# A change to a kernel

A Trainium2 kernel in raw Bass. Each change is traced through the code before it is run; then its result is given, and at the end why.

## The inputs

From the reference program:

~~~python
D_MODEL = 1024
BATCH = 1
SEQ = 256
DEPTH = 2
N_MIXERS = 2
CONV_CHANNELS = D_MODEL
CONV_WIDTH = 31
HEAD_DIM = 64
HEADS_PER_GROUP = 4
DILATION_PAIRS = ((128, 1), (512, 4), (2048, 16))
N_GROUPS = len(DILATION_PAIRS)
N_HEADS = N_GROUPS * HEADS_PER_GROUP
D_ATTN = N_HEADS * HEAD_DIM
N_BUCKETS = 32
REL_MAX_DISTANCE = 2048
D_FF = -(-8 * D_MODEL // (3 * 256)) * 256
EPS = 1e-6
N_CONV_LAYERS = (DEPTH + 1) // 2
N_ATTN_LAYERS = DEPTH // 2
NEG_INF = -1e30
N_EVEN = (DEPTH + 1) // 2
N_ODD = DEPTH // 2
A_HEADS = D_MODEL // (4 * HEAD_DIM)
B_HEADS = D_MODEL // (2 * HEAD_DIM)
IDX_HEADS = 8
IDX_DIM = 64
TOPK_MAX = 256
C_HEADS = D_MODEL // HEAD_DIM
C_KV_HEADS = C_HEADS // 4
WINDOW = 128
FFN_HIDDEN = ((8 * D_MODEL // 3 + 255) // 256) * 256
Q_BLOCK = 128
NORM_EPS = 1e-6
EVEN_COLS = sum(EVEN_SIZES)
ODD_SIZES = (C_HEADS * HEAD_DIM, C_KV_HEADS * HEAD_DIM, C_KV_HEADS * HEAD_DIM)
ODD_COLS = sum(ODD_SIZES)
_drawn_inputs = setup_inputs
def setup_inputs(seed=0):
    out = dict(first_inputs(seed))
    for name, value in second_inputs(seed + 1).items():
        if name != "x":
            out[name + "_2"] = value
    return out
def setup_inputs(seed=0):
    import zlib
    import numpy as np
    out = dict(_drawn_inputs(seed))
    spreads = {}
    factors = {'conv_b_pw1': 4.965,
     'conv_b_dw': 2.94,
     'conv_ln_b': 5.83,
     'conv_b_pw2': 3.888,
     'norm_mix_2': 3.503,
     'norm_ffn_2': 7.197,
     'qn_a_2': 8.0,
     'kn_a_2': 8.0,
     'lam_q1_2': 4.285,
     'lam_k1_2': 3.817,
     'lam_q2_2': 8.0,
     'lam_k2_2': 8.0,
     'subln_a_2': 8.0,
     'qn_b_2': 8.0,
     'kn_b_2': 8.0,
     'qn_c_2': 106.715,
     'kn_c_2': 150.932,
     'sinks_c_2': 200.0}
    for name, (base, spread) in spreads.items():
        noise = np.random.default_rng([zlib.crc32(name.encode()), seed]).standard_normal(out[name].shape)
        drawn = base * np.exp(spread * noise) if base else spread * noise
        out[name] = __import__('jax').numpy.asarray(drawn.astype(out[name].dtype))
    for name, factor in factors.items():
        out[name] = (out[name] * factor).astype(out[name].dtype)
    return out
~~~

## The kernel

This version passes the check below. Parts that the changes do not touch are left out, as marked.

~~~python
from contextlib import ExitStack
import numpy as np
import concourse.bass as bass
from concourse import mybir
F32 = mybir.dt.float32
F32R = mybir.dt.float32r
ALU = mybir.AluOpType
ACT = mybir.ActivationFunctionType
AX = mybir.AxisListType
P = 128
T = 256
D = 1024
KD = 8
KF = 22
EPS = 1e-6
UW = T + 28
TW = T + 64
# ... lines 18 to 25 left out
AACC = 5
ADA_COLS = 512
ADA_K = 2
ADA_PARTS = KD // ADA_K
N_ADA = 2 * 6 * D // ADA_COLS * ADA_PARTS
# ... lines 31 to 43 left out
DILATED = (0, 6, 2, 8, 4, 10, 1, 7, 3, 9, 5, 11, 12, 14, 16, 13, 15, 17)
# ... lines 45 to 48 left out
class Product:
    def __init__(self, name, tiles, kts, lead=0, order=None, double=(), banks=(0, 1, 2, 3, 4)):
        self.name, self.tiles, self.kts, self.double, self.banks = name, tiles, kts, double, banks
        self.order = tuple(order or range(kts))
        self.lead = lead
        self.seq = ([(n, kt) for kt in self.order for n in range(lead)]
                    + [(m, kt) for n in range(lead, tiles) if n - 1 not in double
                       for kt in self.order for m in ((n, n + 1) if n in double else (n,))])
PRODUCTS = [
    Product("pw1", 16, KD, 4), Product("pw2", 8, KD, 4),
    Product("gu0", 44, KD, 3, banks=(0, 1, 2, 3, 4, 5)), Product("dn0", 8, KF, 3, banks=(0, 1, 2, 3, 4, 5)),
    Product("mixd", 18, KD, 2, double=(12, 14, 16), banks=(0, 1, 2, 3)),
    Product("outd", 8, 6, 2, (0, 2, 4, 1, 3, 5), banks=(0, 1, 2, 3)),
    Product("gu1", 44, KD, 3, banks=(0, 1, 2, 3, 4, 5)), Product("dn1", 8, KF, 3, banks=(0, 1, 2, 3, 4, 5)),
    Product("mixe", 23, KD, 2, banks=(0, 1, 2)), Product("oute", 8, KD, 3, (0, 1, 4, 5, 2, 6, 3, 7), banks=(0, 1, 2)),
    Product("gu2", 44, KD, 3, banks=(0, 1, 2, 3, 4, 5)), Product("dn2", 8, KF, 3, banks=(0, 1, 2, 3, 4, 5)),
    Product("mixo", 12, KD, 2, banks=(0, 1, 2)), Product("outo", 8, KD, 3, banks=(0, 1, 2)),
    Product("gu3", 44, KD, 3, banks=(0, 1, 2, 3, 4, 5)), Product("dn3", 8, KF, 3, banks=(0, 1, 2, 3, 4, 5)),
]
PROD = {p.name: p for p in PRODUCTS}
def number_products():
    block = slot = mm = 0
    bank_slot, unit_mm = {}, {}
    for p in PRODUCTS:
        p.first_slot, p.block, p.slot, p.bank, p.before, p.tile_mm, p.tile_unit = slot, {}, {}, {}, {}, {}, {}
        for nt in range(p.tiles):
            n = 2 if nt in p.double else 0 if nt - 1 in p.double else 1
            p.slot[nt] = tuple(range(slot, slot + n))
            for s in p.slot[nt]:
# ... lines 78 to 80 left out
            slot += n
        p.slots = slot - p.first_slot
        p.first_block = block
        for nt, kt in p.seq:
            p.block[nt, kt] = block
            block += 1
        total = sum(q.tiles * q.kts for q in PRODUCTS)
        for nt, kt in p.seq:
            if nt - 1 in p.double:
                continue
            b = p.block[nt, kt] + (nt in p.double)
            last = b % BLK == BLK - 1 or b == total - 1
            for s in p.slot[nt]:
                if last or kt == p.order[-1]:
                    mm += 1
                if kt == p.order[-1]:
                    p.tile_mm[s] = mm
            if last:
                unit_mm[b // BLK] = mm
            if kt == p.order[-1]:
                p.tile_unit[nt] = b // BLK
    return block, slot, unit_mm
N_BLOCKS, N_SLOTS, UNIT_MM = number_products()
N_UNITS = -(-N_BLOCKS // BLK)
def first_unit(name):
    return PROD[name].first_block // BLK
def split_to(name, nt):
    return min(PROD[name].tile_unit[nt] + LOOK, N_UNITS - 1)
def low_to(name, nt):
    v = split_to(name, nt)
# ... lines 111 to 117 stand in the diff
    for name, until in ADA_UNTIL:
        a, b = first_unit(name) + LOOK, first_unit(ADA_ENDS[name]) + LOOK
        b -= {"dn2": 9}.get(name, 0)
        had = n
        for v in range(a, b):
# ... lines 123 to 127 left out
FFN_SLOTS = [(f"{a}{f}", nt) for f in range(4) for a, n in (("gu", 44), ("dn", 8)) for nt in range(n)]
def number_sums():
    at, b = {}, 0
    for name, nt in FFN_SLOTS:
        upto = low_to(name, nt - 1 if name == "dn2" and nt else nt)
        done = sum(k for v, k in ADA_AFTER.items() if v <= upto)
# ... lines 134 to 170 left out
NORM_SET = (1, 1, 0, 0, 1, 1, 0, 0)
NORM_RST = (0, 2, 3, 4, 5, 7, 8, 9)
LN_SET, YD_SET, YE_SET, YO_SET = 0, 1, 0, 1
NORM_OF = {1: "pw2", 2: "dn0", 3: "outd", 4: "dn1", 5: "oute", 6: "dn2", 7: "outo"}
HH_BEFORE = {1: "pw1", 2: "pw2", 3: "mixd", 4: "outd", 5: "mixe", 6: "gu2", 7: "mixo"}
FFN_NORM = (1, 3, 5, 7)
NORMED = {2: 6, 3: 6}
NORMED_PUT = {2: "oute", 3: "outo"}
# ... lines 179 to 186 stand in the diff
QB = ((0, 128), (128, 384))
ALLP = slice(0, P)
def rows64(h):
    return slice(64 * (h % 2), 64 * (h % 2) + 64)
def kind_e(c):
# ... lines 192 to 195 left out
    def __init__(self, cols_, kind, before=None):
        self.kind = [kind(c) for c in cols_]
        n = dict(before.total) if before else {"query": 0, "key": 0, "value": 0, "plain": 0, "norm": 0, "bank": 0}
        self.no, self.norm, self.bank = [], [], []
# ... lines 200 to 213 left out
    n, at = 0, {}
# ... lines 215 to 231 left out
class Queue:
    def __init__(self, e):
        self.e, self.had, self.n, self.own = e, {}, {}, None
    def wait_ge(self, sem, value):
        if self.had.get(sem.num, 0) < value:
            self.had[sem.num] = value
            self.e.wait_ge(sem, value)
    def then_inc(self, ins, sem, by=1):
        self.n[sem.num] = self.n.get(sem.num, 0) + by
        self.own = (sem, self.n[sem.num])
        ins.then_inc(sem, by)
    def settle(self):
        self.wait_ge(*self.own)
class Signals:
    def __init__(self, new):
        self.vec, self.vecb, self.k128 = new("vec"), new("vecb"), new("k128")
        self.xs = [new(f"xs{i}") for i in range(len(X_PARTS))]
        self.row, self.kdist, self.wq, self.koh = new("row"), new("kdist"), new("wq"), new("koh")
        self.rel, self.kmask, self.bd, self.out = new("rel"), new("kmask"), new("bd"), new("out")
        self.raw = [new(f"raw{i}") for i in range(RAW)]
        self.ara = [new(f"ara{i}") for i in range(ARAW)]
        self.uw = [new(f"uw{i}") for i in range(3)]
        self.ur = [new(f"ur{i}") for i in range(3)]
        self.tb = [new(f"tb{i}") for i in range(2)]
        self.be = [new(f"be{i}") for i in range(2)]
        self.bo = [new(f"bo{i}") for i in range(3)]
        self.hi, self.lo, self.mm, self.ev = new("hi"), new("lo"), new("mm"), new("ev")
        self.hi0, self.lo0 = new("hi0"), new("lo0")
        self.hh, self.hl = new("hh"), new("hl")
        self.sq, self.sqa, self.tot = new("sq"), new("sqa"), new("tot")
        self.sq2, self.sqa2, self.tot2 = new("sq2"), new("sqa2"), new("tot2")
        self.sd, self.rst, self.twa, self.twb, self.xf = new("sd"), new("rst"), new("twa"), new("twb"), new("xf")
        self.ada, self.asum, self.arow, self.atr = new("ada"), new("asum"), new("arow"), new("atr")
        self.amod, self.sh, self.gn, self.cond = new("amod"), new("sh"), new("gn"), new("cond")
        self.silu, self.gm, self.gh, self.gl = new("silu"), new("gm"), new("gh"), new("gl")
        self.nx, self.nhh, self.nhl = new("nx"), new("nhh"), new("nhl")
        self.eps, self.id32, self.uz, self.dg, self.sig, self.u = new("eps"), new("id32"), new("uz"), new("dg"), new("sig"), new("u")
        self.relm, self.bv, self.cvt, self.cva, self.lnp, self.lnv = (
            new("relm"), new("bv"), new("cvt"), new("cva"), new("lnp"), new("lnv"))
        self.lnt, self.lnx, self.lnq, self.lnf, self.lns, self.lnh, self.lnl = (
            new("lnt"), new("lnx"), new("lnq"), new("lnf"), new("lns"), new("lnh"), new("lnl"))
        self.colt, self.colc, self.dsc, self.dmax, self.dex = new("colt"), new("colc"), new("dsc"), new("dmax"), new("dex")
        self.dlog, self.de1, self.dsh, self.dtr, self.dpt = new("dlog"), new("de1"), new("dsh"), new("dtr"), new("dpt")
        self.dwe, self.dhh, self.dhl = new("dwe"), new("dhh"), new("dhl")
        self.qsq, self.bon, self.b5, self.qex = new("qsq"), new("bon"), new("b5"), new("qex")
        self.kr, self.qf, self.kc, self.pl, self.vb = new("kr"), new("qf"), new("kc"), new("pl"), new("vb")
        self.gqk, self.lam, self.lamx, self.iw, self.esc = new("gqk"), new("lam"), new("lamx"), new("iw"), new("esc")
        self.relu, self.sco, self.top, self.sel = new("relu"), new("sco"), new("top"), new("sel")
        self.em, self.ex, self.efa, self.esp = new("em"), new("ex"), new("efa"), new("esp")
        self.etr, self.b6, self.ewe, self.b7 = new("etr"), new("b6"), new("ewe"), new("b7")
        self.dsq, self.dno, self.dln, self.yhh, self.yhl = new("dsq"), new("dno"), new("dln"), new("yhh"), new("yhl")
        self.sk, self.osc, self.om, self.oex, self.ofa = new("sk"), new("osc"), new("om"), new("oex"), new("ofa")
        self.osp, self.otr, self.opt, self.owe, self.ohh, self.ohl = (
            new("osp"), new("otr"), new("opt"), new("owe"), new("ohh"), new("ohl"))
def program(nc, wall, ada, x_in, vec_in, wq_in, row_in, rel_in, k128, kdist, koh, kmask, kbias, scratch, uscr, out):
    with ExitStack() as ctx:
        S = Signals(lambda name: ctx.enter_context(nc.semaphore("s_" + name)))
        def sb(name, shape, dt=F32, stack=ctx):
            return stack.enter_context(nc.sbuf_tensor(name, shape, dt))
        raw = [sb(f"raw{i}", [P, BLK * P]) for i in range(RAW)]
        whi = [sb(f"whi{i}", [P, BLK * P], F32R) for i in range(RING)]
        wlo = [sb(f"wlo{i}", [P, BLK * P], F32R) for i in range(RING)]
        X = sb("X", [P, KD, T])
        sb("padh", [P, 48])
# ... lines 296 to 303 stand in the diff
        vec, row = sb("vec", [P, NVEC]), sb("row", [P, NROW])
        MOD, GM, FG, cond = sb("MOD", [P, 96]), sb("GM", [P, 4, 8]), sb("FG", [P, 8]), sb("cond", [P, 8])
        eps2, bcols = sb("eps2", [P, 2]), sb("bcols", [P, 8])
        epsb, epse = eps2[:, 0:1], eps2[:, 1:2]
        bcol = [bcols[:, i:i + 1] for i in range(8)]
        gqk, sc, rcol, lamt = sb("gqk", [P, 3]), sb("sc", [P, 8]), sb("rcol", [P, 2]), sb("lamt", [P, 2, 64])
        TMP = [sb(f"tmp{i}", [P, T]) for i in range(9)]
        TN = [sb(f"tn{i}", [P, T]) for i in range(2)]
        TS = [sb(f"ts{i}", [P, T]) for i in range(2)]
        TG, TU = TMP[0:3], TMP[3:5]
        TM, TQ, TX = TMP[0:6], TMP[6:9], TMP[5:9]
        bank = [ctx.enter_context(nc.psum_tensor(f"ps{i}", [P, 512], F32)) for i in range(8)]
        with ExitStack() as st:
            U = sb("U", [P, KD, 31 + T], F32, st)
            CV = sb("CV", [P, KD, T], F32, st)
            DG = [sb(f"DG{i}", [P, 32, 32], F32, st) for i in range(3)]
# ... lines 320 to 347 left out
        with ExitStack() as st:
            sb("padg", [P, 16], F32, st)
            GH, GL = sb("GH", [P, KF, T], F32R, st), sb("GL", [P, KF, T], F32R, st)
# ... lines 351 to 366 left out
        def slot_of(name, nt):
            return PROD[name].slot[nt][-1]
        def end_mm(name):
            return PROD[name].tile_mm[slot_of(name, PROD[name].tiles - 1 - (PROD[name].tiles - 2 in PROD[name].double))]
# ... lines 371 to 374 left out
        def norm_user(tiles, n):
            t = tiles if tiles is TE or n >= TE.total["norm"] else TE
# ... lines 377 to 381 left out
        def tensor_program():
            pe = Queue(nc.tensor)
            def product(name, hh, hl, width, ready, after=None, before=None, middle=None, later=None):
                p, tokens = PROD[name], (hh, hl, width, ready)
                for nt, kt in p.seq:
                    if nt - 1 in p.double:
                        continue
                    if before and nt == 0:
                        before(kt)
                    two = nt in p.double
                    u, c = divmod(p.block[nt, kt], BLK)
# ... lines 393 to 399 stand in the diff
                        pe.wait_ge(S.lo0, 1)
                    else:
                        pe.wait_ge(S.hi, u + 1)
                        pe.wait_ge(S.lo, u + 1)
                    for tt, s in enumerate(p.slot[nt]):
                        if kt == p.order[0] and p.before[s] is not None:
                            pe.wait_ge(S.ev, p.before[s] + 1)
                        ps = bank[p.bank[s]]
                        if two:
                            o, cols = ps[:, 0:2 * P], slice(tt * P, (tt + 1) * P)
                            mm = [(hh[:, kt, cols], wh), (hh[:, kt, cols], wl), (hl[:, kt, cols], wh)]
# ... lines 411 to 416 stand in the diff
                        if last or kt == p.order[-1]:
                            pe.then_inc(ins, S.mm)
                    if kt == p.order[-1] and after:
                        after(nt)
                    if kt == p.order[3] and middle and (nt == 0 or nt >= p.lead):
                        middle(nt)
            def total(i):
                pe.wait_ge(S.k128, 48)
# ... lines 425 to 428 left out
            def norm_ready(i):
                def ready(kt):
                    pe.wait_ge(S.hl, 8 * i + kt + 1)
                    if i >= 4:
                        pe.wait_ge(S.sh, 2 * (i - 3))
                return ready
            def sums(name, nt):
                if (name, nt) in SUM_AT:
# ... lines 437 to 440 left out
                    for i in range(4):
                        ins = pe.e.matmul(bank[6][32 * i:32 * i + 32, :], ones[:, 0:32], aacc[(4 * b + i) % AACC][:, :],
                                          start=True, stop=True)
                    pe.then_inc(ins, S.asum)
                if (name, nt) in TURN_AT:
                    pe.wait_ge(S.arow, TURN_AT[name, nt] + 1)
                    for j in range(4):
                        ins = pe.e.transpose(bank[6][:, j * P:(j + 1) * P], arow[:, j * P:(j + 1) * P], ident[:, :])
                    pe.then_inc(ins, S.atr)
            def convolution():
                def taps(j):
# ... lines 452 to 456 left out
                    for m in range(8):
                        for r in range(4):
                            ins = pe.e.matmul(bk[32 * r:32 * r + 32, 0:T], DG[j % 3][:, 8 * r + m, :],
                                              UR[j % 3][:, r, 4 * m:4 * m + T], start=(m == 0), stop=(m == 7))
                    pe.then_inc(ins, S.cvt)
# ... lines 462 to 476 left out
                product("pw1", HH[NORM_SET[0]], HL[NORM_SET[0]], T, norm_ready(0), after,
# ... lines 478 to 483 left out
                pe.wait_ge(S.ev, PROD["pw1"].first_slot + PROD["pw1"].slots)
# ... lines 485 to 495 left out
                product("pw2", HH[LN_SET], HL[LN_SET], T, lambda kt: pe.wait_ge(S.lnl, kt + 1))
            def feed_forward(f):
                i = FFN_NORM[f]
                def after(nt):
                    if nt == 0 and f not in NORMED:
                        total(i)
                    sums(f"gu{f}", nt)
                def before(kt):
# ... lines 504 to 510 stand in the diff
            def scores(bk, q, k):
                pe.e.matmul(bk[:, 0:128], q[:, 0:128], k[:, 0:128], start=True, stop=True)
                return pe.e.matmul(bk[:, 128:384], q[:, 128:256], k[:, 0:256], start=True, stop=True)
            def turn(bk, s):
                for i in range(3):
                    ins = pe.e.transpose(bk[:, i * P:(i + 1) * P], s[:, i * P:(i + 1) * P], ident[:, :])
                return ins
# ... lines 518 to 520 left out
            def dilated():
                def step(what, hs):
                    heads = (hs, hs + 4, hs + 8)
                    if what == "score":
                        for g, h in enumerate(heads):
                            n = 3 * hs + g
                            pe.wait_ge(S.ev, max(slot_of("mixd", DILATED.index(h // 2)), slot_of("mixd", DILATED.index(6 + h // 2))) + 1)
# ... lines 528 to 537 left out
                    if what == "weigh":
                        pe.wait_ge(S.dmax, 28)
                        pe.wait_ge(S.ev, PROD["mixd"].first_slot + PROD["mixd"].slots - (2 if hs < 2 else 0))
# ... lines 541 to 547 left out
                def after(nt):
                    if nt == 0:
                        total(2)
                    if nt == 11:
                        pe.wait_ge(S.rst, NORM_RST[2] + 1)
                        pe.wait_ge(S.dpt, 2)
                        for tt in range(2):
                            ins = pe.e.transpose(bank[7][:, tt * P:(tt + 1) * P], RST[NORM_RST[2] % 2][:, tt * P:(tt + 1) * P], ident[:, :])
                        pe.then_inc(ins, S.colt)
# ... lines 557 to 563 left out
                product("mixd", HH[NORM_SET[2]], HL[NORM_SET[2]], T, norm_ready(2), after)
                product("outd", HH[YD_SET], HL[YD_SET], T,
                        lambda kt: pe.wait_ge(S.dhl, 3 * (2 * (kt % 2) + 1) + kt // 2 + 1), None, before)
            def project(tiles, s):
# ... lines 568 to 573 left out
                if tiles.kind[m] == "value":
                    pe.wait_ge(S.vb, tiles.no[m] + 1)
                    for tt in range(2):
                        ins = pe.e.transpose(bank[5][:, tt * P:(tt + 1) * P], TM[m % 6][:, tt * P:(tt + 1) * P], ident[:, :])
                else:
                    pe.wait_ge(S.qsq, tiles.norm[m] + 1)
                    ins = pe.e.matmul(bank[5][:, 0:T], bones[:, :], TQ[tiles.norm[m] % 3][:, :], start=True, stop=True)
                pe.then_inc(ins, S.bon)
# ... lines 582 to 591 left out
            def even():
                def score_bank(call):
                    n = SCORES_E.index(call)
                    if n < 2:
                        pe.wait_ge(S.ev, PROD["mixe"].first_slot)
# ... lines 597 to 603 left out
                def step(what, k):
# ... lines 605 to 633 left out
                    if what == "sweigh":
                        for g in range(2):
                            pe.wait_ge(S.b6, BANK6_E["sturn", 2 * k + g])
                            ins = weigh(bank[7][rows64(g), 0:T], lambda tt: eV[:, tt, 512:576],
                                        eP[(TURNED_E["sturn", 2 * k + g] - 1) % 5])
                        pe.then_inc(ins, S.ewe)
# ... lines 640 to 643 left out
                def slot(s):
# ... lines 645 to 657 left out
                def ready(kt):
# ... lines 659 to 664 left out
            def odd():
                def step(what, hp):
                    if what == "score":
                        query_done(TO, hp)
                        key_done(TO, 8 + hp // 4)
                        for g in range(2):
                            n = 2 * hp + g
                            if n < 2:
                                pe.wait_ge(S.ev, PROD["mixo"].first_slot)
# ... lines 674 to 681 left out
                    if what == "weigh":
# ... lines 683 to 686 left out
                        for g in range(2):
                            kv = (2 * hp + g) // 4
                            ins = weigh(bank[7][rows64(g), 0:T], lambda tt: oV[:, tt, kv * 64:(kv + 1) * 64], oP[(2 * hp + g) % 8])
                        pe.then_inc(ins, S.owe)
                def slot(s):
# ... lines 692 to 699 left out
                product("outo", HH[YO_SET], HL[YO_SET], T, lambda kt: pe.wait_ge(S.ohl, kt + 1), None, lambda kt: slot(24 + kt))
# ... lines 701 to 708 left out
        def scalar_program():
            ac = Queue(nc.scalar)
            made = [0]
            def act(o, i, func, sem, **kw):
                ac.then_inc(ac.e.activation(o, i, func, **kw), sem)
            def load(o, i, sem):
                ac.then_inc(ac.e.dma_start(o, i), sem, 16)
            def highs(upto):
                for v in range(made[0], upto + 1):
                    ac.wait_ge(S.raw[v % RAW], 16 * (v // RAW + 1))
                    if v >= RING:
                        ac.wait_ge(S.mm, UNIT_MM[v - RING])
# ... lines 721 to 727 left out
            def streamed(i, nt):
                if i:
                    ac.wait_ge(S.ev, slot_of(NORM_OF[i], nt) + 1)
                else:
                    ac.wait_ge(S.xs[min(nt // 2, len(X_PARTS) - 1)], 16)
            def norm_high(i, nt):
                streamed(i, nt)
                if i:
                    ac.wait_ge(S.mm, end_mm(HH_BEFORE[i]))
# ... lines 737 to 802 left out
            def convolution():
# ... lines 804 to 816 left out
                def taps(j):
                    ac.wait_ge(S.cvt, j + 1)
                    ac.wait_ge(S.vecb, 16)
                    act(CV[:, j, :], bank[5 + j % 2][:, 0:T], ACT.Identity, S.cva, bias=V("bdw", j))
# ... lines 821 to 826 left out
                for nt in range(16):
# ... lines 828 to 835 left out
                    if nt % 2 == 0:
                        ac.wait_ge(S.ev, slot_of("pw1", nt) + 1)
                        act(TMP[nt % 8][:, :], TMP[nt % 8][:, :], ACT.Sigmoid, S.sig, bias=V("bp1", 8 + nt // 2))
# ... lines 839 to 841 left out
                    if nt == TAPS_AFTER + 2 * SHIFT + 1:
                        ac.wait_ge(S.lnt, 1)
                        act(SQB[:, :], bank[7][:, 0:T], ACT.Copy, S.cva, scale=1.0 / (SHIFT * P))
# ... lines 845 to 856 left out
                for kt in range(KD):
                    ac.wait_ge(S.lnf, kt + 1)
                    act(SQ8[:, kt, :], CV[:, kt, :], ACT.Silu, S.lns, bias=V("lnb", kt))
                    ac.settle()
                    act(HH[LN_SET][:, kt, 0:T], SQ8[:, kt, :], ACT.Copy, S.lnh)
# ... lines 862 to 868 stand in the diff
                    act(HH[1 - NORM_SET[i]][:, kt, 0:T], TX[kt % 4][:, :], ACT.Identity, S.nhh, bias=mod(f - 2, 3, kt))
                for s in range(2 * KF + 2):
                    if s == 0 and f in NORMED:
                        highs(first_unit(name) + LOOK)
                        norm_root(i)
                    if s < 2 * KF:
                        highs(split_to(name, s))
                    if s == 0 and f not in NORMED:
                        norm_root(i)
                    m = s // 2
                    if f in NORMED and 1 <= s <= KD // 2:
                        normed_high(2 * s - 2)
# ... lines 881 to 902 stand in the diff
            def dilated():
                def step(what, hs):
                    heads = (hs, hs + 4, hs + 8)
                    ST = aST[hs % 2]
                    if what == "exp":
                        ac.wait_ge(S.dmax, 7 * hs + 7)
                        for g in range(3):
                            for i, (a, b) in enumerate(QB):
                                act(aS[hs % 2][:, g, a:b], aS[hs % 2][:, g, a:b], ACT.Exp, S.dex, scale=1.0,
                                    bias=ST[:, 1, 2 * g + i:2 * g + i + 1], accum_out=ST[:, 2, 2 * g + i:2 * g + i + 1])
# ... lines 913 to 917 left out
                    if what == "turn":
                        for n in range(3 * hs, 3 * hs + 3):
# ... lines 920 to 922 left out
                            act(aP[n % 6][:, :], bank[6 + n % 2][:, 0:384], ACT.Copy, S.dpt)
                    if what == "weigh":
                        ac.wait_ge(S.mm, end_mm("gu0"))
                        for g, h in enumerate(heads):
                            ac.wait_ge(S.dwe, 3 * hs + max(g, 1) + 1)
                            act(HH[YD_SET][rows64(h), h // 2, 0:T], bank[4 + g // 2][rows64(h), g % 2 * T:g % 2 * T + T],
                                ACT.Copy, S.dhh)
                for nt in range(18):
                    if nt - 1 in PROD["mixd"].double:
                        continue
                    highs(split_to("mixd", nt))
# ... lines 934 to 942 left out
            def project(tiles, name, s, gain, outs):
                k = tiles.kind
                m = (s - 6) // 2
                if s % 2 == 0 and 0 <= m < len(k) and k[m] == "key":
                    ac.wait_ge(S.kr, tiles.no[m] + 1)
                    for rs, o in outs(m):
                        ins = ac.e.activation(o, TM[m % 6][rs, :], ACT.Copy, scale=gain(m)[rs, :])
                    ac.then_inc(ins, S.kc)
                m = (s - 4) // 2
                if s % 2 == 0 and 0 <= m < len(k) and k[m] != "plain":
                    ac.wait_ge(S.bon, tiles.bank[m] + 1)
                    if k[m] == "value":
                        act(outs(m), bank[5][:, 0:T].rearrange("p (a b) -> p a b", a=2), ACT.Copy, S.b5)
# ... lines 956 to 961 left out
                if s % 2 and 0 <= m < len(k):
                    t, b = TM[m % 6], bcol[m % 6]
                    ac.wait_ge(S.ev, slot_of(name, m) + 1)
# ... lines 965 to 973 left out
            def even():
# ... lines 975 to 985 left out
                def step(what, k):
# ... lines 987 to 995 left out
                    if what in ("dexp", "sexp"):
                        j = item(what, k)
                        ac.wait_ge(S.em, 5 * j + 5)
                        for g in range(2):
                            for i, (a, b) in enumerate(QB):
                                act(eS[j % 3][:, g, a:b], eS[j % 3][:, g, a:b], ACT.Exp, S.ex, scale=0.125,
                                    bias=eST[j % 3][:, 1, 2 * g + i:2 * g + i + 1],
# ... lines 1003 to 1025 left out
                def slot(s):
# ... lines 1027 to 1041 left out
            def odd():
# ... lines 1043 to 1051 left out
                def step(what, hp):
                    if what == "exp":
                        ac.wait_ge(S.om, 7 * hp + 7)
                        ST = oST[hp % 3]
                        for g in range(2):
                            for i, (a, b) in enumerate(QB):
                                act(oS[hp % 3][:, g, a:b], oS[hp % 3][:, g, a:b], ACT.Exp, S.oex, scale=0.125,
                                    bias=ST[:, 1, 2 * g + i:2 * g + i + 1], accum_out=ST[:, 2, 2 * g + i:2 * g + i + 1])
# ... lines 1060 to 1065 left out
                    if what == "weigh":
                        ac.wait_ge(S.mm, end_mm("gu2"))
                        ac.wait_ge(S.owe, hp + 1)
                        act(HH[YO_SET][:, hp, 0:T], bank[7][:, 0:T], ACT.Copy, S.ohh)
                def slot(s):
# ... lines 1071 to 1089 left out
        def vector_program():
            dv = Queue(nc.vector)
            made, ada_at = [0], [0]
            def tt(o, a, b, op, sem):
                dv.then_inc(dv.e.tensor_tensor(o, a, b, op), sem)
            def ts(o, a, s, s2, op, op2, sem):
                dv.then_inc(dv.e.tensor_scalar(o, a, s, s2, op) if op2 is None else dv.e.tensor_scalar(o, a, s, s2, op, op2), sem)
# ... lines 1097 to 1129 left out
            def norm_low(i, nt):
                dv.wait_ge(S.hh, 8 * i + nt + 1)
# ... lines 1132 to 1136 left out
            def ended(name, nt, at=0):
                p = PROD[name]
                s = p.slot[nt][at]
                dv.wait_ge(S.mm, p.tile_mm[s])
                return bank[p.bank[s]]
            def rooted(name):
                k = NORM_RST[{"pw1": 0, "gu0": 1, "mixd": 2, "gu1": 3, "mixe": 4, "gu2": 5, "mixo": 6, "gu3": 7}[name]]
                dv.wait_ge(S.rst, 7 if name == "mixe" else k + 1)
                return RST[k % 2]
            def shift(i):
                c = {4: 0, 5: 24, 6: 48, 7: 72}[i]
                src = MOD[:, c:c + 8].unsqueeze(2).broadcast_to([P, KD, 2])
                hh, hl = HH[NORM_SET[i]][:, :, T:T + 2], HL[NORM_SET[i]][:, :, T:T + 2]
                dv.wait_ge(S.mm, end_mm(HH_BEFORE[i]))
                dv.wait_ge(S.amod, {4: 1, 5: 2, 6: 4, 7: 5}[i])
                dv.then_inc(dv.e.tensor_copy(hh, src), S.sh)
# ... lines 1153 to 1166 left out
            def residual(name, i, scale, op, before=None):
# ... lines 1168 to 1173 left out
                for nt in range(p.tiles):
# ... lines 1175 to 1178 left out
                    ps = ended(name, nt)
# ... lines 1180 to 1185 left out
                    else:
                        dv.wait_ge(S.hl, 8 * j + nt + 1)
# ... lines 1188 to 1193 left out
            def convolution():
# ... lines 1195 to 1208 left out
                for nt in range(16):
# ... lines 1210 to 1215 left out
                    ps = ended("pw1", nt)
# ... lines 1217 to 1219 left out
                    if nt % 2:
                        dv.wait_ge(S.sig, n + 1)
                        dv.wait_ge(S.ev, nt + 1)
# ... lines 1223 to 1248 left out
                for kt in range(KD + 2):
# ... lines 1250 to 1255 left out
                    if kt >= 2:
                        dv.wait_ge(S.lnh, kt - 1)
                        tt(HL[LN_SET][:, kt - 2, 0:T], SQ8[:, kt - 2, :], HH[LN_SET][:, kt - 2, 0:T].bitcast(F32),
                           ALU.subtract, S.lnl)
                residual("pw2", 1, lambda nt: V("bp2", nt), ALU.add)
            def feed_forward(f, scale):
                i, name = FFN_NORM[f], f"gu{f}"
                def normed_scaled(kt):
                    if kt >= 4:
                        dv.wait_ge(S.nhl, normed_tiles(f, kt - 4))
                    stt(TX[kt % 4][:, :], X[:, kt, :], gain(i, kt), rooted(name)[:, :], ALU.mult, ALU.mult, S.nx)
                def normed_low(kt):
                    other = 1 - NORM_SET[i]
                    dv.wait_ge(S.nhh, normed_tiles(f, kt))
                    stt(HL[other][:, kt, 0:T], TX[kt % 4][:, :], mod(f - 2, 3, kt), HH[other][:, kt, 0:T].bitcast(F32),
                        ALU.add, ALU.subtract, S.nhl)
                for s in range(2 * KF + 3):
                    if s == 0 and f in NORMED:
# ... lines 1274 to 1277 left out
                    if s < 2 * KF:
                        lows(low_to(name, s))
                    if s == 0 and f not in NORMED:
                        inverse(NORM_RST[i])
                    if f in NORMED and 1 <= s <= KD // 2:
                        for kt in (2 * s, 2 * s + 1):
                            if kt < KD:
                                normed_scaled(kt)
                        normed_low(2 * s - 2)
                        normed_low(2 * s - 1)
                    if s % 2 == 0 and s >= 4:
                        m = s // 2 - 2
# ... lines 1290 to 1311 stand in the diff
                            t, b = TG[N % 3], bcol[N % 2]
                            dv.wait_ge(S.gl, max(N - 2, 0))
                            if f >= 2:
# ... lines 1315 to 1328 stand in the diff
                    gains(0, 1)
                    dv.settle()
                    c = VCOL["fin"]
                    tt(FG[:, :], GM[:, 0, :], vec[:, c:c + 8], ALU.mult, S.gn)
                if f == 2:
                    gains(1, 0)
                residual(f"dn{f}", i + 1 if f < 3 else None, scale, ALU.mult)
            def scored(o, m, bk, bias, sem):
                for i, (a, b) in enumerate(QB):
                    dv.then_inc(dv.e.tensor_tensor_reduce(o[:, a:b], bk[:, a:b], bias[:, a:b], 1.0, -3e38, ALU.add, ALU.max,
                                                          m[:, i:i + 1]), sem)
            def dilated():
# ... lines 1341 to 1387 left out
                for nt in range(18):
# ... lines 1389 to 1395 left out
                    if nt == 0:
                        dv.wait_ge(S.mm, end_mm("dn0"))
                    if nt in p.double:
                        for at in range(2):
                            ps = ended("mixd", nt, at)
# ... lines 1401 to 1403 left out
                    else:
                        ps, c = ended("mixd", nt), DILATED[nt]
# ... lines 1406 to 1423 left out
            def taken(tiles, name, m):
                ps = ended(name, m)
# ... lines 1426 to 1428 left out
                dv.then_inc(dv.e.tensor_copy(bcol[m % 6][:, :], ps[:, T:T + 1]), S.ev)
            def even():
# ... lines 1431 to 1523 left out
                def slot(s):
# ... lines 1525 to 1534 left out
                    if s in (5, 7, 9, 11):
                        for kt in (s - 5, s - 4):
                            dv.wait_ge(S.rst, 7)
                            dv.wait_ge(S.sq2, kt + 1)
                            dv.wait_ge(S.hl, 8 * 4 + kt + 1)
# ... lines 1540 to 1546 left out
            def odd():
                def step(what, hp):
                    s2, ST = oS[hp % 3], oST[hp % 3]
                    M, NM, DEN, FA, SE = (ST[:, i, :] for i in range(5))
                    if what == "const":
                        gains(1, 1)
                        tt(gqk[:, 2:3], V("qnc"), V("knc"), ALU.mult, S.gqk)
                        dv.wait_ge(S.mm, end_mm("dn2"))
# ... lines 1555 to 1579 left out
                def slot(s):
# ... lines 1581 to 1603 left out
            def tt(o, a, b, op, sem):
                po.then_inc(po.e.tensor_tensor(o, a, b, op), sem)
# ... lines 1606 to 1657 left out
        def sync_program():
# ... lines 1659 to 1718 left out
            def load_tb(hs):
                if hs < 2:
                    sp.wait_ge(S.mm, end_mm("dn0"))
# ... lines 1722 to 1730 left out
            for nt in tiles("mixd"):
# ... lines 1732 to 1737 left out
            def load_be(hd):
                if hd < 2:
                    sp.wait_ge(S.mm, end_mm("dn1"))
# ... lines 1741 to 1746 left out
            for nt in tiles("mixe"):
# ... lines 1748 to 1753 left out
            def load_bo(hp):
                if hp < 3:
                    sp.wait_ge(S.mm, end_mm("dn2"))
# ... lines 1757 to 1769 left out
            for kt in range(KD):
                sp.wait_ge(S.ev, slot_of("dn3", kt) + 1)
# ... lines 1772 to 1873 left out
~~~

## The check

Each version is built for the chip and then run in the instruction-level simulator with its race detector on. The run must end, and the outputs must be finite and agree with the reference within bounds. A version can fail by a data race, a semaphore race, a deadlock, NaN or inf, wrong values, a read of memory that it has not written, or a refusal by the build. The simulator fills memory that was never written with NaN and refuses most reads of bytes that still belong to an earlier tile.

## Change 1, to the kernel above

~~~diff
--- before.py
+++ after.py
@@ -111,7 +111,7 @@
     return v if v == N_UNITS - 1 else v - 1
 def at_first(upto, nt):
     return min(upto, 5 + nt + nt // 3)
-ADA_UNTIL = (("gu0", 17), ("dn0", 27), ("mixd", 35), ("gu1", 52), ("dn1", 62), ("mixe", 68), ("gu2", 87), ("dn2", N_ADA))
+ADA_UNTIL = (("gu0", 20), ("dn0", 34), ("mixd", 42), ("gu1", 62), ("dn1", 76), ("mixe", 82), ("gu2", 82), ("dn2", N_ADA))
 ADA_ENDS = {"gu0": "dn0", "dn0": "mixd", "mixd": "gu1", "gu1": "dn1", "dn1": "mixe", "mixe": "gu2", "gu2": "dn2", "dn2": "mixo"}
 def number_ada():
     steps, n = {}, 0
@@ -179,8 +179,6 @@
 TOTAL_AT = 4
 def normed(f, nt):
     return f in NORMED and nt >= NORMED[f]
-def plain_pairs(f, m):
-    return sum(1 for g in range(f + 1) for i in range(KF if g < f else m + 1) if not normed(g, 2 * i))
 def normed_tiles(f, kt):
     return KD * sum(1 for g in NORMED if g < f) + kt + 1
 SLOPE_S = [-8.0 * 2.0 ** -(h + 1.0) for h in range(8)]
@@ -296,8 +294,8 @@
         with ExitStack() as st:
             SQC, SQD = sb("SQC", [P, T], F32, st), sb("SQD", [P, T], F32, st)
             TS2 = [sb(f"tt{i}", [P, T], F32, st) for i in range(2)]
-        HH = [sb(f"HH{i}", [P, KD, TW], F32R) for i in range(2)]
-        HL = [sb(f"HL{i}", [P, KD, TW], F32R) for i in range(2)]
+        HB = [sb(f"HB{i}", [P, 2, KD, TW], F32R) for i in range(2)]
+        HH, HL = [b[:, 0] for b in HB], [b[:, 1] for b in HB]
         RST = [sb(f"RST{i}", [P, T]) for i in range(2)]
         SQA, SQB = sb("SQA", [P, T]), sb("SQB", [P, T])
         ident, ones, bones = sb("ident", [P, P]), sb("ones", [P, P]), sb("bones", [P, P])
@@ -393,7 +391,8 @@
                     c1 = c + 2 if two else c + 1
                     last = c1 == BLK or p.block[nt, kt] + two == N_BLOCKS - 1
                     wh, wl = whi[u % RING][:, c * P:c1 * P], wlo[u % RING][:, c * P:c1 * P]
-                    hh, hl, width, ready = later[1:] if later and nt >= later[0] else tokens
+                    wide = later is not None and nt >= later[0]
+                    hh, hl, width, ready = later[1] if wide else tokens
                     ready(kt)
                     if u == 0 and c < FIRST_BLOCKS:
                         pe.wait_ge(S.hi0, 1)
@@ -411,6 +410,11 @@
                         else:
                             o = ps[:, 0:width]
                             mm = [(wh, hh[:, kt, 0:width]), (wh, hl[:, kt, 0:width]), (wl, hh[:, kt, 0:width])]
+                        if wide:
+                            pe.e.matmul(ps[:, :].rearrange("p (a t) -> p a t", a=2), wh, later[2][:, :, kt, 0:T],
+                                        start=(kt == p.order[0]), stop=False)
+                            ins = pe.e.matmul(o, wl, hh[:, kt, 0:T], start=False, stop=(kt == p.order[-1]))
+                            continue
                         for i, (l, r) in enumerate(mm):
                             ins = pe.e.matmul(o, l, r, start=(kt == p.order[0] and i == 0),
                                               stop=(kt == p.order[-1] and i == 2))
@@ -504,7 +508,9 @@
                     if kt == TOTAL_AT and f in NORMED:
                         total(i)
                 other = 1 - NORM_SET[i]
-                later = (NORMED[f], HH[other], HL[other], T, lambda kt: pe.wait_ge(S.nhl, normed_tiles(f, kt))) if f in NORMED else None
+                later = None
+                if f in NORMED:
+                    later = NORMED[f], (HH[other], HL[other], T, lambda kt: pe.wait_ge(S.nhl, normed_tiles(f, kt))), HB[other]
                 product(f"gu{f}", HH[NORM_SET[i]], HL[NORM_SET[i]], T + 2 if f >= 2 else T, norm_ready(i), after, before, None, later)
                 product(f"dn{f}", GH, GL, T, lambda kt: pe.wait_ge(S.gl, KF * f + kt + 1),
                         lambda nt: sums(f"dn{f}", nt))
@@ -862,7 +868,7 @@
                 residual("pw2", 1)
                 act(cond[:, :], vec[:, VCOL["c"]:VCOL["c"] + 8], ACT.Silu, S.cond)
             def feed_forward(f):
-                i, name, p = FFN_NORM[f], f"gu{f}", PROD[f"gu{f}"]
+                i, name = FFN_NORM[f], f"gu{f}"
                 def normed_high(kt):
                     ac.wait_ge(S.nx, normed_tiles(f, kt))
                     ac.wait_ge(S.mm, end_mm(NORMED_PUT[f]))
@@ -881,22 +887,13 @@
                         normed_high(2 * s - 1)
                     if s % 2 and m >= 1:
                         N = KF * f + m - 1
-                        if normed(f, 2 * m - 2):
-                            ac.wait_ge(S.ev, slot_of(name, 2 * m - 1) + 1)
-                        else:
-                            ac.wait_ge(S.gm, plain_pairs(f, m - 1))
+                        ac.wait_ge(S.gm, N + 1)
                         act(GH[:, m - 1, :], TG[N % 3][:, :], ACT.Copy, S.gh)
                     if s % 2 and m < KF:
                         N = KF * f + m
-                        if normed(f, 2 * m):
-                            gate = p.slot[2 * m][0]
-                            ac.wait_ge(S.mm, p.tile_mm[gate])
-                            ac.wait_ge(S.gl, N - 2)
-                            act(TG[N % 3][:, :], bank[p.bank[gate]][:, 0:T], ACT.Silu, S.silu)
-                        else:
-                            ac.wait_ge(S.ev, slot_of(name, 2 * m) + 1)
-                            act(TG[N % 3][:, :], TG[N % 3][:, :], ACT.Silu, S.silu,
-                                bias=bcol[N % 2][:, 0:1] if f >= 2 else 0.0)
+                        ac.wait_ge(S.ev, slot_of(name, 2 * m) + 1)
+                        act(TG[N % 3][:, :], TG[N % 3][:, :], ACT.Silu, S.silu,
+                            bias=bcol[N % 2][:, 0:1] if f >= 2 and not normed(f, 2 * m) else 0.0)
                     if s < 2 * KF:
                         sums(name, s)
                 residual(f"dn{f}", i + 1 if f < 3 else None)
@@ -1290,22 +1287,16 @@
                         N = KF * f + m
                         dv.wait_ge(S.gh, N + 1)
                         tt(GL[:, m, :], TG[N % 3][:, :], GH[:, m, :].bitcast(F32), ALU.subtract, S.gl)
-                    if s % 2 == 0 and 2 <= s <= 2 * KF and not normed(f, s - 2):
+                    if s % 2 == 0 and 2 <= s <= 2 * KF:
                         N = KF * f + s // 2 - 1
                         g, u = TG[N % 3], TU[N % 2]
                         dv.wait_ge(S.silu, N + 1)
                         dv.wait_ge(S.ev, slot_of(name, s - 1) + 1)
-                        if f >= 2:
+                        if f >= 2 and not normed(f, s - 1):
                             stt(g[:, :], u[:, :], bcol[2 + N % 2][:, 0:1], g[:, :], ALU.add, ALU.mult, S.gm)
                         else:
                             tt(g[:, :], u[:, :], g[:, :], ALU.mult, S.gm)
-                    if s < 2 * KF and normed(f, s):
-                        if s % 2:
-                            N = KF * f + s // 2
-                            g, ps = TG[N % 3], ended(name, s)
-                            dv.wait_ge(S.silu, N + 1)
-                            dv.then_inc(dv.e.tensor_tensor(g[:, :], ps[:, 0:T], g[:, :], ALU.mult), S.ev, 2)
-                    elif s < 2 * KF:
+                    if s < 2 * KF:
                         N = KF * f + s // 2
                         ps = ended(name, s)
                         if s % 2 == 0:
@@ -1315,14 +1306,14 @@
                                 dv.wait_ge(S.silu, N - 1)
                         else:
                             t, b = TU[N % 2], bcol[2 + N % 2]
-                            if N:
-                                dv.wait_ge(S.gm, plain_pairs(f, s // 2 - 2) if s >= 4 else plain_pairs(f - 1, KF - 1) if f else 0)
-                        if f >= 2:
+                            dv.wait_ge(S.gm, max(N - 1, 0))
+                        if normed(f, s):
+                            tt(t[:, :], ps[:, 0:T], ps[:, T:2 * T], ALU.add, S.ev)
+                        elif f >= 2:
                             dv.e.tensor_tensor(t[:, :], ps[:, 0:T], rooted(name)[:, :], ALU.mult)
                             dv.then_inc(dv.e.tensor_copy(b[:, :], ps[:, T:T + 1]), S.ev)
                         else:
                             tt(t[:, :], ps[:, 0:T], rooted(name)[:, :], ALU.mult, S.ev)
-                    if s < 2 * KF:
                         turned_sums(name, s)
                 if f == 1:
                     gains(0, 0)
~~~

### Trace

1. The diff, hunk by hunk.
- `ADA_UNTIL`: new cumulative limits per product; touches the modulation streaming schedule (aacc, bank 6, S.ada/S.asum/S.amod by number).
- `plain_pairs` removed.
- HH and HL become views of two `HB` tensors of `[P, 2, KD, TW]`.
- `product`: `later` is now (first tile, tokens, wide tensor), with a flag `wide`.
- `product`: a wide branch with a 512-column matmul into the whole bank, a 256-column one, and `continue`. Touches gu2/gu3 banks 0 to 5 and S.mm.
- `feed_forward` on PE: builds the new `later`.
- Scalar: drops `p`; waits S.gm by N + 1; SiLU always from TG after S.ev.
- Vector: multiply into TG for every pair (S.gm); normed tiles evacuated by an add of the two bank halves (S.ev).

2. HB space and views. Before: four tensors of 8 * 320 * 4 = 10240 bytes per partition. After: two of 20480. The sum is 40960 both ways. `HH[i][:, kt, 0:T]` indexes `b[:, 0]`, which is `[P, KD, TW]`, so shapes agree. The view `later[2][:, :, kt, 0:T]` is `[P, 2, T]`, with parts hh and hl of tile kt. Closed.

3. Are both halves written before the wide read? The ready closure waits `S.nhl >= normed_tiles(f, kt)`. `normed_low(kt)` writes `HL[other][:, kt, 0:T]` and signals nhl, after its own wait on `S.nhh`, which the Activation write of `HH[other]` signals. nhl therefore covers hl directly and hh through nhh. Closed.

4. Wide matmul geometry. Moving columns: 2 * 256 = 512. Output: 512 fp32 = 2048 bytes, exactly one bank, within the Trainium skill's PSUM limit. At kt = order[0] the first matmul has start=True, which clears the bank and writes all 512 columns; the second, on `ps[:, 0:T]` with start=False, adds. Left half: wh*hh + wl*hh; right half: wh*hl. Their sum is the old three-term product. `width` is T in the later tokens, so `o` is `ps[:, 0:256]`. Arithmetic intended is sound.

5. Does the wide branch still signal S.mm? The printed loop is `for tt, s in enumerate(p.slot[nt]):`. Its body contains, at one indentation, `if wide:`, then `for i, (l, r) in enumerate(mm):`, then `if last or kt == p.order[-1]:` with `pe.then_inc(ins, S.mm)`. The new branch ends in `continue`, whose nearest enclosing loop is the `tt, s` loop. gu2 has no double tiles, so that loop has one trip; `continue` leaves it without reaching `pe.then_inc(ins, S.mm)`. The branch itself signals nothing: its two matmuls carry no `then_inc`. So no wide tile increments S.mm, neither at kt = order[-1] nor at a unit's last block.

6. Do the counts expect those increments? `number_products` still does `if last or kt == p.order[-1]: mm += 1` for every slot, and `p.tile_mm[s] = mm`. For gu2, NORMED[2] = 6, so tiles 0 to 5 are plain and 6 to 43 wide. At tile 5's end S.mm equals tile_mm of slot 5. tile_mm of slot 6 is at least one more. The PE program adds nothing to S.mm between.

7. Follow the waiters. Vector at f = 2, s = 6: 6 < 44, so `ps = ended(name, s)` runs `dv.wait_ge(S.mm, p.tile_mm[s])`. The value is short by at least 1, and Vector stops there. Vector's S.ev for slot 6 is never issued.
Could PE run on to non-wide tiles and supply later increments? gu2 uses six banks, and each tile begins with `pe.wait_ge(S.ev, p.before[s] + 1)`. The lines filling `before` and `bank` are left out, but 38 wide tiles cannot pass through six banks without waiting for one of their evacuations. PE also needs S.lo from Vector (`pe.wait_ge(S.lo, u + 1)`), whose issue follows Vector's stalled position. The next plain product, dn2, waits `S.gl >= KF * 2 + kt + 1`, which needs Vector to finish every gu2 pair. PE therefore blocks inside gu2.
Scalar needs `S.ev >= slot_of("gu2", 6) + 1` for its SiLU, and `S.mm >= UNIT_MM[v - RING]` for new weights; neither arrives. The wait cycle is PE on Vector, Vector on PE.

8. Can another instruction raise S.mm? The printed sums signal S.asum, turns S.atr, taps S.cvt. UNIT_MM and tile_mm count product matmuls only, so any extra increment would break the passing numbering. The hang is certain on every schedule that reaches gu2.

9. Legality of the add: `tt(t[:, :], ps[:, 0:T], ps[:, T:2 * T], ALU.add, S.ev)` has two tensor inputs in PSUM. The Trainium skill's PSUM page states that VectorE may take at most one and that a second is read as zeros with no error reported. On chip the wh*hl term would be lost. Could the build refuse it? The page describes a silent wrong read, not a refusal, so this stays a second fault, reached only after the wait of step 7, with a build refusal possible but unsupported.

10. Other counters. S.gm: Vector now increments once per pair for all 22, so Scalar's N + 1 fits. TU[N % 2] was last read by the multiply for pair N - 2, which is increment N - 1: `dv.wait_ge(S.gm, max(N - 1, 0))` fits. TG[N % 3] waits `S.gl >= N - 2`, which closes pair N - 3. S.ev is one per slot, against the former single increment of 2 for a pair, so totals agree. The bias is dropped for normed pairs, whose boundary 6 is even, so gate and up switch together. Closed.

11. ADA: N_ADA = 2 * 6 * 1024 / 512 * 4 = 96. `gu2` at 82 equals `mixe` at 82, giving gu2 no steps, and dn2 gets 14. Whether the dn2 range holds them depends on lines left out; open.

12. Weighing. The skipped `then_inc` is certain and stops Vector at gu2 tile 6, before the two-PSUM add ever executes. The add could only come first as a build refusal, which no page supports. Forecast: the kernel builds and hangs in the simulator in the third feed-forward.

Verdict before the run: it deadlocks (chance of passing: 2 in 100).

### Result

The version was refused by the build.

~~~text
AssertionError: tensor_tensor: in0 and in1 cannot both be in PSUM; an instruction reads at most one non-scalar input from PSUM (copy one to SBUF first)
  line 1767, in program: vector_program()
  line 1590, in vector_program: feed_forward(2, lambda nt: mod(0, 5, nt))
  line 1311, in feed_forward: tt(t[:, :], ps[:, 0:T], ps[:, T:2 * T], ALU.add, S.ev)
  line 1091, in tt: dv.then_inc(dv.e.tensor_tensor(o, a, b, op), sem)
~~~

## Trying a fix

Step 9 found it: line 1311 of the message is the wide-tile `tensor_tensor`, with `ps[:, 0:T]` as in0 and `ps[:, T:2 * T]` as in1. One half must reach SBUF first, settled before the add. Step 5's skipped `pe.then_inc(ins, S.mm)` is mended too.

~~~diff
--- before.py
+++ after.py
@@ -263,5 +263,5 @@
         self.amod, self.sh, self.gn, self.cond = new("amod"), new("sh"), new("gn"), new("cond")
         self.silu, self.gm, self.gh, self.gl = new("silu"), new("gm"), new("gh"), new("gl")
-        self.nx, self.nhh, self.nhl = new("nx"), new("nhh"), new("nhl")
+        self.nx, self.nhh, self.nhl, self.half = new("nx"), new("nhh"), new("nhl"), new("half")
         self.eps, self.id32, self.uz, self.dg, self.sig, self.u = new("eps"), new("id32"), new("uz"), new("dg"), new("sig"), new("u")
         self.relm, self.bv, self.cvt, self.cva, self.lnp, self.lnv = (
@@ -415,5 +415,5 @@
                                         start=(kt == p.order[0]), stop=False)
                             ins = pe.e.matmul(o, wl, hh[:, kt, 0:T], start=False, stop=(kt == p.order[-1]))
-                            continue
+                            mm = []
                         for i, (l, r) in enumerate(mm):
                             ins = pe.e.matmul(o, l, r, start=(kt == p.order[0] and i == 0),
@@ -1309,5 +1309,7 @@
                             dv.wait_ge(S.gm, max(N - 1, 0))
                         if normed(f, s):
-                            tt(t[:, :], ps[:, 0:T], ps[:, T:2 * T], ALU.add, S.ev)
+                            dv.then_inc(dv.e.tensor_copy(t[:, :], ps[:, T:2 * T]), S.half)
+                            dv.settle()
+                            tt(t[:, :], ps[:, 0:T], t[:, :], ALU.add, S.ev)
                         elif f >= 2:
                             dv.e.tensor_tensor(t[:, :], ps[:, 0:T], rooted(name)[:, :], ALU.mult)
~~~

The copy and the add each read one PSUM tensor. `dv.settle()` orders the copy before the add, so `S.ev` still rises once per slot and frees the bank after both reads. With `mm` empty, the plain loop is skipped and the wide tile reaches `pe.then_inc`. One more semaphore is taken. The unread part of the modulation schedule and the right half's missing `stop=True` remain the main risks, so passing is likely but not sure. Chance of passing: 77 in 100.

The patched version passed the check.

The run confirms both mends together: the add is built, the run ends and the values agree. Neither mend ran alone, so the hang of step 7 is not proven, and the patched version was not run on a chip. The patch cures the fault and keeps the 512-column matmul. It gives up Vector's single evacuating instruction: each wide tile now has a copy, a wait on its own count in `S.half` and an add.

## Why change 1 failed

The deciding rule is that a VectorE instruction may take at most one tensor input from PSUM. It stands in the assertion, and the Trainium skill's PSUM page sets the same limit. Before the change Vector read, of the normed tiles in `gu2` and `gu3`, only the odd ones, with `tensor_tensor(g[:, :], ps[:, 0:T], g[:, :], ALU.mult)`, one input in PSUM and one in SBUF.

For the increment, the rule is that each matmul which `number_products` counts must raise `S.mm`. Before the change every tile fell through to `pe.then_inc(ins, S.mm)`.

On a chip. The build refuses this version, so no program exists and nothing reaches a chip.

The trace in hindsight. Steps 9 and 12 went wrong. Step 9 quoted the right line and the one-PSUM-input rule, but then concluded that the add "stays a second fault, reached only after the wait of step 7", with a refusal "possible but unsupported". What it says of the page is true. The false step is that it gave a refusal too little weight, although the check lists "a refusal by the build".

Step 12 ranked the add after the hang because Vector stops "before the two-PSUM add ever executes". That compares execution times, whereas a builder judges the operand when `vector_program()` emits the line, whatever the semaphores would do later. The two PSUM slices and the rule were enough to see before the run that the operand is illegal; that the builder enforces the rule is shown only by the message.

The second fault of steps 5 to 8 follows from the code, but the hang itself was not run. The patched version lacks that fault: `mm = []` empties the plain loop, and the wide tile goes on to the increment.

To carry over. When a change gives a Vector instruction two tensor inputs, check that at most one of them is in PSUM, whether or not both lie in the same bank. Rank an operand that the builder may refuse above any hang, because a refusal comes while the program is being emitted.
